# A change to a kernel

A Trainium2 kernel in Tile. Each change is traced through the code before it is run; then its result is given, and at the end why.

## The inputs

From the reference program:

~~~python
D_MODEL = 1024
BATCH = 1
SEQ = 128
DEPTH = 2
DEC_BATCH = 1
DEC_SEQ = 256
PAST_LEN = 128
GRID_W = 64
N_HEADS = 8
QK_NOPE = 64
QK_ROPE = 32
V_HEAD = 64
Q_LORA = 384
KV_LORA = 256
AXIS_ROPE = QK_ROPE // 2
ROPE_THETA = 10000.0
Q_BLOCK = 128
W_CONF = D_MODEL // 4
CONF_K = 31
W_SC = D_MODEL // 4
SC_K = 3
W_FN = D_MODEL // 4
FN_GROUPS = 4
FN_GROUP_W = W_FN // FN_GROUPS
N_BRANCH = 4
FF_HIDDEN = ((8 * D_MODEL // 3 + 255) // 256) * 256
EPS = 1e-6
OFF_QA = 0
OFF_KVA = OFF_QA + Q_LORA
OFF_CONF = OFF_KVA + KV_LORA + QK_ROPE
OFF_SC = OFF_CONF + 2 * W_CONF
OFF_FN = OFF_SC + 3 * W_SC
OFF_GATE = OFF_FN + W_FN
IN_COLS = OFF_GATE + N_BRANCH * D_MODEL
kernel_name = 'hybrid_mla_conv_fourier_diffusion_step'
_drawn_inputs = setup_inputs
def setup_inputs(seed: int = 0) -> dict:
    key = jax.random.key(seed)
    ks = iter(jax.random.split(key, 40))
    def nrm(shape, scale):
        return jax.random.normal(next(ks), shape, jnp.float32) * scale
    def gain(shape):
        return 1.0 + nrm(shape, 0.02)
    d = D_MODEL
    return {
        'x_prompt': nrm((BATCH, SEQ, d), 1.0),
        'x_sample': nrm((DEC_BATCH, DEC_SEQ, d), 1.0),
        'cache_ckv': nrm((DEC_BATCH, DEPTH, PAST_LEN, KV_LORA), 1.0),
        'cache_krope': nrm((DEC_BATCH, DEPTH, PAST_LEN, QK_ROPE), 1.0),
        'c': nrm((DEC_BATCH, d), 1.0),
        'c_ctx': nrm((d,), 1.0),
        'w_ada': nrm((DEPTH, d, 6 * d), 0.5 * d ** -0.5),
        'b_ada': nrm((DEPTH, 6 * d), 0.01),
        'g_norm1': gain((DEPTH, d)),
        'g_norm2': gain((DEPTH, d)),
        'w_in': nrm((DEPTH, d, IN_COLS), d ** -0.5),
        'g_qa': gain((DEPTH, Q_LORA)),
        'w_qb': nrm((DEPTH, Q_LORA, N_HEADS * (QK_NOPE + QK_ROPE)), Q_LORA ** -0.5),
        'g_kva': gain((DEPTH, KV_LORA)),
        'w_kvb': nrm((DEPTH, KV_LORA, N_HEADS * (QK_NOPE + V_HEAD)), KV_LORA ** -0.5),
        'w_o_mla': nrm((DEPTH, N_HEADS * V_HEAD, d), (N_HEADS * V_HEAD) ** -0.5),
        'w_conf_dw': nrm((DEPTH, CONF_K, W_CONF), CONF_K ** -0.5),
        'b_conf_dw': nrm((DEPTH, W_CONF), 0.01),
        'g_conf_ln': gain((DEPTH, W_CONF)),
        'b_conf_ln': nrm((DEPTH, W_CONF), 0.01),
        'w_conf_pw': nrm((DEPTH, W_CONF, d), W_CONF ** -0.5),
        'w_sc_conv': nrm((DEPTH, SC_K, W_SC), SC_K ** -0.5),
        'w_sc_out': nrm((DEPTH, W_SC, d), W_SC ** -0.5),
        'w_fn': nrm((DEPTH, W_FN, d), W_FN ** -0.5),
        'w_out': nrm((DEPTH, d, d), d ** -0.5),
        'w_ffn_gate': nrm((DEPTH, d, FF_HIDDEN), d ** -0.5),
        'w_ffn_up': nrm((DEPTH, d, FF_HIDDEN), d ** -0.5),
        'w_ffn_down': nrm((DEPTH, FF_HIDDEN, d), FF_HIDDEN ** -0.5),
        'g_final': gain((d,)),
    }
def setup_inputs(seed=0):
    import zlib
    import numpy as np
    out = dict(_drawn_inputs(seed))
    spreads = {}
    factors = {'cache_ckv': 5.12,
     'cache_krope': 8.0,
     'b_ada': 3.076,
     'g_norm1': 2.845,
     'g_norm2': 6.742,
     'g_qa': 8.0,
     'g_kva': 7.691,
     'b_conf_dw': 23.988,
     'g_conf_ln': 53.297,
     'b_conf_ln': 182.823,
     'g_final': 20.052}
    for name, (base, spread) in spreads.items():
        noise = np.random.default_rng([zlib.crc32(name.encode()), seed]).standard_normal(out[name].shape)
        drawn = base * np.exp(spread * noise) if base else spread * noise
        out[name] = __import__('jax').numpy.asarray(drawn.astype(out[name].dtype))
    for name, factor in factors.items():
        out[name] = (out[name] * factor).astype(out[name].dtype)
    return out
~~~

## The kernel

This version passes the check below. Parts that the changes do not touch are left out, as marked.

~~~python
from collections import deque
from contextlib import ExitStack
import numpy as np
import concourse.bass as bass
import concourse.tile as tile
from concourse import mybir
from concourse._compat import with_exitstack
from concourse.masks import make_identity
F32 = mybir.dt.float32
F32R = mybir.dt.float32r
AF = mybir.ActivationFunctionType
ALU = mybir.AluOpType
AX = mybir.AxisListType
D = 1024
DEPTH = 2
TP = 128
TS = 256
TT = TP + TS
NH = 8
FF = 2816
EPS = 1e-6
# ... lines 22 to 38 left out
C_P, C_S, C_FOLD = 256, 386, 902
KR_COLS = 640 + np.arange(32)
PP = slice(0, TP)
SS = slice(TP, TT)
# ... lines 43 to 46 left out
    tiles = [t * 128 + np.arange(128) for t in range(5)]
# ... lines 48 to 65 left out
    for tag, c0, tiles in (("fn", 1952, (0, 1)), ("conf", 672, (2, 3))):
# ... lines 67 to 104 left out
def _plan():
    items = [("h", 1, 0, k) for k in range(4)]
    half = deque(("h", 1, 1, k) for k in range(4))
    first = deque(("h", 0, j, k) for j in range(2) for k in range(4))
    bias = deque(("b", k) for k in range(8))
# ... lines 110 to 147 left out
    def get(self):
        return self.free.popleft()
    def put(self, *ts):
        self.free.extend(ts)
class _Stream:
    def __init__(self, nc, ws, plan, raw_p, split_p, on_ada, before_chunk, mid_chunk):
        self.nc, self.ws, self.items = nc, ws, plan
        self.raw_p, self.split_p = raw_p, split_p
# ... lines 156 to 161 left out
        self.raw = {}
# ... lines 163 to 171 left out
    def _first_unread(self):
        i = self.pos
        limit = self.mains[self.n_split] if self.n_split < len(self.mains) else len(self.items)
        while i < len(self.items) and self.items[i][0] == "m" and i < limit:
            i += 1
        return i
    def load(self):
        top = min(self._first_unread() + N_RAW, len(self.items))
        while self.n_dma < top:
            i = self.n_dma
            n = self._width(i)
            t = self.raw_p.tile([128, 1024], F32, name="raw")
            for c in ((0, 512), (512, 1024)) if i == self.mains[0] else ((0, n),):
                self.nc.sync.dma_start(out=t[:, c[0]:c[1]], in_=self.ws[i][:, c[0]:c[1]])
                if i in self.extra:
                    self.extra.pop(i)()
# ... lines 188 to 190 left out
    def _hi(self):
# ... lines 192 to 196 left out
        self.nc.scalar.copy(hi[:, n], r[:, n])
        self.halves[i] = [hi]
    def _split(self, parts=1):
# ... lines 200 to 202 left out
        hi, r, w = self.halves[i][0], self.raw.pop(i), self._width(i)
# ... lines 204 to 211 left out
    def split_first(self):
        r = self.raw.pop(self.mains[0])
# ... lines 214 to 216 left out
        for n in (slice(0, 512), slice(512, 1024)):
            self.nc.scalar.copy(hi[:, n], r[:, n])
# ... lines 219 to 231 left out
    def adas(self, most=99):
        while most and self.pos < len(self.items) and self.items[self.pos][0] != "m":
            most -= 1
            self.load()
            self.on_ada(self.items[self.pos], self.raw.pop(self.pos))
            self.pos += 1
    def chunk(self):
# ... lines 239 to 250 left out
        self.cur = self.halves.pop(self.pos)
        self.blocks = self.items[self.pos][1]
# ... lines 253 to 256 left out
    def block(self, tag, width=1):
        if self.b == self.end:
            self.chunk()
        b = self.b
        assert self.blocks[b][0] == tag, (self.blocks[b][:4], tag)
        self.b += width
        return tuple(t[:, b * 128:(b + width) * 128] for t in self.cur)
class _Tasks:
    def __init__(self):
        self.q = deque()
        self.turn = 0
        self.last = 0
    def add(self, fn, cost=1.0, delay=1, name=None):
        self.q.append((fn, cost, delay, name))
    def first(self, fn, cost=1.0):
        self.q.appendleft((fn, cost, 0, None))
    def run(self, budget):
        self.turn += 1
        fresh = budget >= 0
        while self.q and self.turn >= self.last + self.q[0][2] and (fresh or self.q[0][1] <= budget):
            fn, cost, _, _ = self.q.popleft()
            fn()
            budget -= cost
            fresh = False
            self.last = self.turn
        return budget
    def until(self, name):
        while any(t[3] == name for t in self.q):
            self.q.popleft()[0]()
        self.last = self.turn
@with_exitstack
def kernel_body(ctx: ExitStack, tc: tile.TileContext, ws, xin, vec, cv, cc, kr, wkr, tab_d, dft_d,
# ... lines 289 to 292 left out
    const = ctx.enter_context(tc.tile_pool(name="const", bufs=1))
    raw_p = ctx.enter_context(tc.tile_pool(name="raw_p", bufs=N_RAW))
    split_p = ctx.enter_context(tc.tile_pool(name="split_p", bufs=N_SPLIT))
    act_p = ctx.enter_context(tc.tile_pool(name="act_p", bufs=1))
    soft_p = ctx.enter_context(tc.tile_pool(name="soft_p", bufs=2))
    small = ctx.enter_context(tc.tile_pool(name="small", bufs=8))
    ps_acc = ctx.enter_context(tc.tile_pool(name="ps_acc", bufs=3, space=bass.MemoryType.PSUM))
    ps_s = ctx.enter_context(tc.tile_pool(name="ps_s", bufs=2, space=bass.MemoryType.PSUM))
    ps_t = ctx.enter_context(tc.tile_pool(name="ps_t", bufs=2, space=bass.MemoryType.PSUM))
    ps_a = ctx.enter_context(tc.tile_pool(name="ps_a", bufs=1, space=bass.MemoryType.PSUM))
    F = _Slots(act_p, N_F, [128, 400], F32, "f")
    R = _Slots(act_p, N_R, [128, 386], F32R, "r")
    x = const.tile([128, 8, TT], F32, name="x")
    vecs = const.tile([128, vec.shape[1]], F32, name="vecs")
    tab = const.tile([128, 2, TS], F32, name="tab")
    dft = const.tile([128, C_FOLD + 128], F32, name="dft")
    kr_w = const.tile([128, 8, 32], F32, name="kr_w")
    ident = const.tile([128, 128], F32, name="ident")
# ... lines 311 to 317 stand in the diff
    bias0 = const.tile([128, 8, 2], F32, name="bias0")
    gqa_s = const.tile([128, DEPTH, 3], F32, name="gqa_s")
    dw_h = const.tile([128, DEPTH, 2, 31], F32, name="dw_h")
    ln_h = const.tile([128, 2, DEPTH, 2], F32, name="ln_h")
    kT = const.tile([128, NH, 512], F32, name="kT")
    v_sb = const.tile([128, 4, 512], F32, name="v_sb")
    c_row = kT[:, 0:4, :].rearrange("p a b -> p (a b)")
    junk = kT[:, 4:8, :].rearrange("p a b -> p (a b)")
    cpad = [const.tile([128, 429], F32, name=f"cpad{i}") for i in range(2)]
    spad = [const.tile([128, 387], F32, name=f"spad{i}") for i in range(2)]
    def vv(name, *shape):
        o, n = V0[name]
        a = vecs[:, o:o + n]
        if len(shape) == 2:
            return a.rearrange("p (a b) -> p a b", a=shape[0])
        if len(shape) == 3:
            return a.rearrange("p (a b c) -> p a b c", a=shape[0], b=shape[1])
        return a
    b_ada = vv("b_ada", DEPTH, 6, 8)
    g_norm = {1: vv("g_norm1", DEPTH, 8), 2: vv("g_norm2", DEPTH, 8)}
    g_qa = vv("g_qa", DEPTH, 3)
    g_kva = vv("g_kva", DEPTH, 2)
    w_dw = vv("w_conf_dw", DEPTH, 2, 31)
    b_dw = vv("b_conf_dw", DEPTH, 2)
    g_ln = vv("g_conf_ln", DEPTH, 2)
    b_ln = vv("b_conf_ln", DEPTH, 2)
    w_sc = vv("w_sc_conv", DEPTH, 2, 3)
    g_fin = vv("g_final")
# ... lines 346 to 348 left out
    HALVES = ((PP, 0), (SS, 1))
    def mm(out, lhsT, rhs, start=True, stop=True):
        pe.matmul(out, lhsT=lhsT, rhs=rhs, start=start, stop=stop)
    def mm3(out, w, m, start, stop, n=AT):
        mm(out, w[0], m[0][:, n], start, False)
        mm(out, w[0], m[1][:, n], False, False)
        mm(out, w[1], m[0][:, n], False, stop)
    def tt(out, a, b, op):
        dve.tensor_tensor(out=out, in0=a, in1=b, op=op)
    def ts(out, a, s, op):
        dve.tensor_scalar(out=out, in0=a, scalar1=s, scalar2=None, op0=op)
    def stt(out, a, s, b, op0, op1):
        dve.scalar_tensor_tensor(out=out, in0=a, scalar=s, in1=b, op0=op0, op1=op1)
    def actf(out, a, func, **k):
        act.activation(out=out, in_=a, func=func, **k)
    def tables(name):
        act.preload_act_table_set(name)
    def new_acc():
        return ps_acc.tile([128, 512], F32, name="acc")
    def new_s():
        return ps_s.tile([128, 512], F32, name="sps")
    def new_t():
        return ps_t.tile([128, 512], F32, name="tps")
    def sub_hi(src, hi, lo, n=AT):
        tt(lo[:, n], src, hi[:, n].bitcast(F32), ALU.subtract)
    def split(src, n=AT):
        hi, lo = R.get(), R.get()
        act.copy(hi[:, n], src)
        sub_hi(src, hi, lo, n)
        return hi, lo
    held = []
    def hold(*fns):
        old, held[:] = list(held), fns
        for fn in old:
            fn()
    def split_hi(src, n=AT):
        hi, lo = R.get(), R.get()
        act.copy(hi[:, n], src)
        return (hi, lo), lambda: sub_hi(src, hi, lo, n)
    urgent, tasks, slow, fourier = (_Tasks() for _ in range(4))
    budget = [2.0]
    attn_at, attn_slot = {}, [0]
    ada_ps = [None]
    sh_pad = [None]
    def on_ada(item, raw):
        k = item[-1]
        if item[0] == "d":
            on_row(item, raw)
            return
        if k == 0:
            ada_ps[0] = ps_a.tile([128, 512], F32, name="adaps")
        ps = ada_ps[0]
        if item[0] == "h":
            for e in range(2):
                for j in range(4):
                    mm(ps[32 * j:32 * j + 32, 0:128], silu_c[:, 2 * k + e, :],
                       raw[:, 512 * e + 128 * j:512 * e + 128 * j + 128], k + e == 0, 2 * k + e == 7)
            if k == 3:
                urgent.add(lambda: ada_end(item, ps), 0.5, 0)
# ... lines 408 to 410 left out
        for j in range(4):
            mm(ps[32 * j:32 * j + 32, 0:n], lhsT, raw[:, n * j:n * j + n], k == 0, k == 7)
        if k == 7:
            if item[0] == "b":
                F.put(sh_pad[0])
            urgent.add(lambda: ada_end(item, ps), 0.5, 0)
# ... lines 417 to 421 left out
    def c_rows_tanh():
        actf(junk, c_row, AF.Tanh, scale=0.5)
    def c_rows_silu(r):
        z = c_row[:, r * D:(r + 1) * D]
        stt(z, junk[:, r * D:(r + 1) * D], 1.0, z, ALU.add, ALU.mult)
        rows_ready.append(r)
    def on_row(item, raw):
        _, l, p, t = item
        assert len(rows_ready) == 2
        n_rows[0] += 1
        for r in range(2):
            dve.scalar_tensor_tensor(out=junk[:, 0:D], in0=raw, scalar=0.5, in1=c_row[:, r * D:(r + 1) * D],
                                     op0=ALU.mult, op1=ALU.mult, accum_out=mod[:, l, p, t, r:r + 1])
        if t == 7:
            m = mod[:, l, p]
            tt(m, m, b_ada[:, l, p, :, None].to_broadcast([128, 8, 2]), ALU.add)
            mod_end(l, p, m)
    def mod_end(l, p, m, t=slice(0, 8)):
        if p in (1, 4):
            g = g_norm[1 if p == 1 else 2][:, l, t, None].to_broadcast([128, t.stop - t.start, 2])
            stt(m, m, 1.0, g, ALU.add, ALU.mult)
        elif p == 2:
            ts(m, m, 0.5, ALU.mult)
    def ada_end(item, ps):
# ... lines 446 to 451 left out
        if item[0] == "h":
            _, p, half, _ = item
            t = slice(4 * half, 4 * half + 4)
            dve.transpose(out=tr[:, 0:128], in_=ps[:, 0:128])
            m = mod[:, 0, p, t]
            tt(m, tr[:, 0:128].rearrange("p (t c) -> p t c", c=32)[:, :, 0:2],
               b_ada[:, 0, p, t, None].to_broadcast([128, 4, 2]), ALU.add)
            mod_end(0, p, m, t)
            return
        _, l, p, _ = item
        dve.transpose(out=tr[:, 0:256], in_=ps[:, 0:256])
        m = mod[:, l, p]
        tt(m, tr[:, 0:256].rearrange("p (t c) -> p t c", c=32)[:, :, 0:2],
           b_ada[:, l, p, :, None].to_broadcast([128, 8, 2]), ALU.add)
# ... lines 466 to 469 left out
        pool.memset(t[:, 0:256], 0.0)
        pool.tensor_copy(t[:, 0:256].rearrange("p (k c) -> p k c", c=32)[:, :, 0:2], m)
    def before_chunk():
        urgent.run(9.0)
        for fn in attn_at.get((attn_slot[0], "pe"), ()):
            fn()
    def mid_chunk():
        fourier.run(0.0)
        for fn in attn_at.get((attn_slot[0], "use"), ()):
            fn()
        attn_slot[0] += 1
        left = tasks.run(budget[0])
        if budget[0] >= 0:
            left -= ROW_COST * n_rows[0]
        n_rows[0] = 0
        slow.run(max(left, 0.0) if budget[0] >= 0 else -1.0)
    st = _Stream(nc, ws, plan, raw_p, split_p, on_ada, before_chunk, mid_chunk)
    def proj(tag, hs, out):
        n = len(hs)
        for k in range(n):
            mm3(out, st.block(tag), hs[k], k == 0, k == n - 1)
            st.used()
    def add_sq(src, acc):
        sq = F.get()
        actf(sq[:, AT], src, AF.Square)
        if acc is None:
            return sq
        tt(acc[:, AT], acc[:, AT], sq[:, AT], ALU.add)
        F.put(sq)
        return acc
    def halves(acc, scale=1.0):
        hi, lo = R.get(), R.get()
        actf(hi[:, AT], acc[:, AT], AF.Copy, scale=scale)
        if scale == 1.0:
            sub_hi(acc[:, AT], hi, lo)
        else:
            stt(lo[:, AT], acc[:, AT], scale, hi[:, AT].bitcast(F32), ALU.mult, ALU.subtract)
        F.put(acc)
        return hi, lo
    def mm2(out, w, m, n=AT):
        mm(out, w, m[0][:, n], True, False)
        mm(out, w, m[1][:, n], False, True)
    def rstd_a(m, n, ps):
        mm2(ps[:, AT], ones_r[n], m)
        R.put(*m)
        y, a = F.get(), F.get()
        actf(a[:, AT], ps[:, AT], AF.Ln, bias=eps[:, 0:1])
        actf(y[:, AT], a[:, AT], AF.Exp, scale=-0.5)
        return y, a, ps
    def rstd_b(s):
        y, a, ps = s
        tt(a[:, AT], y[:, AT], y[:, AT], ALU.mult)
        stt(a[:, AT], ps[:, AT], EPS, a[:, AT], ALU.add, ALU.mult)
        dve.tensor_scalar(out=a[:, AT], in0=a[:, AT], scalar1=-0.5, scalar2=1.5, op0=ALU.mult, op1=ALU.add)
        tt(y[:, AT], y[:, AT], a[:, AT], ALU.mult)
# ... lines 525 to 530 stand in the diff
        for n, j in HALVES:
            ts(dst[:, n], src[:, n], A[:, o, j:j + 1], ALU.mult)
    def x_done(o, l, which):
        xv = x[:, o, :]
        if o == 0:
            tables("natural_log_exp_and_others")
        if which is None:
            norm["ss"] = add_sq(xv, norm.get("ss"))
            ts(xv, xv, g_fin[:, o:o + 1], ALU.mult)
            return
        A, B = mods(l, which)
        xa = F.get()
        scale_x(o, xv, xa, A)
        (hi, lo), low = split_hi(xa[:, AT])
# ... lines 545 to 547 left out
        if l == 1 and which == 1:
            pool.tensor_copy(xa[:, TT:TT + 2], B[:, o, :])
        norm["xa", o] = xa
        norm["xs", o] = (hi, lo)
        sq = F.get()
        actf(sq[:, AT], xv, AF.Square)
        def add():
            if o == 0:
                norm["ss"] = sq
            else:
                tt(norm["ss"][:, AT], norm["ss"][:, AT], sq[:, AT], ALU.add)
                F.put(sq)
        hold(low, add)
        if o == 7:
            hold()
            norm["ss"] = halves(norm["ss"])
    def h_hi(k, B):
        hi = R.get()
        for n, j in HALVES:
            actf(hi[:, n], norm["xa", k][:, n], AF.Identity, bias=B[:, k, j:j + 1])
        return hi, R.get()
    def h_lo(k, B, hi, lo):
        t = norm.pop(("xa", k))
        for n, j in HALVES:
            stt(lo[:, n], t[:, n], B[:, k, j:j + 1], hi[:, n].bitcast(F32), ALU.add, ALU.subtract)
# ... lines 573 to 577 left out
    def finish(i, rstd, eng):
        t = norm["xa", i]
        eng.tensor_tensor(out=t[:, AT], in0=t[:, AT], in1=rstd[:, AT], op=ALU.mult)
    def rope_products(g, ps, w2):
        for j in range(4):
            mm(ps[32 * j:32 * j + 32, w2], kr_w[:, 4 * g + j, :], norm["xa", 4 * g + j][:, w2], g == 0, g == 1)
    def outer_psum():
        return [new_acc() for _ in range(3)] + [new_s() for _ in range(2)] + [new_t()]
    def k_outer(l, which, evac):
        ps = outer_psum()
# ... lines 588 to 591 left out
        for k in range(6):
            for t in range(n_t):
                mm3(ps[t][:, w2], st.block("ko"), norm["xs", k], k == 0, False, w2)
                st.used()
                if (k, t) == (1, 3):
                    state = rstd_a(norm.pop("ss"), 1024, new_t())
                elif (k, t) == (2, 0):
                    rstd = rstd_b(state)
            R.put(*norm.pop(("xs", k)))
# ... lines 601 to 607 left out
        for t in range(n_t):
            for k in (6, 7):
                mm3(ps[t][:, w2], st.block("ko"), norm["xs", k], False, k == 7, w2)
                st.used()
# ... lines 612 to 614 left out
        for k in (6, 7):
            R.put(*norm.pop(("xs", k)))
# ... lines 617 to 620 left out
    def first_outer(lat, fn):
        ps = outer_psum()
        A, B = mods(0, 1)
        w0 = []
        def first_products(t):
            m = norm["xs", 0]
            w0.append(st.block("ko"))
            mm(ps[t][:, AT], w0[t][0], m[0][:, AT], True, False)
            if t == 4:
                for i in range(5):
                    mm(ps[i][:, AT], w0[i][0], m[1][:, AT], False, False)
                for i in range(5):
                    mm(ps[i][:, AT], w0[i][1], m[0][:, AT], False, False)
        def raw(ps):
            u = F.get()
            act.copy(u[:, AT], ps[:, AT])
            return u
        for k in range(6):
            for t in range(5):
                if k == 0:
                    first_products(t)
                else:
                    mm3(ps[t][:, AT], st.block("ko"), norm["xs", k], False, False)
                st.used()
                if t == 0:
                    first_prep(k)
                if (k, t) == (3, 2):
                    st.adas()
                    urgent.run(9.0)
                    prep(4)
                    prep(5)
                    st.split_next()
        st.split_next()
        kr_ps = ps[5]
        for t in range(5):
            for k in (6, 7):
                mm3(ps[t][:, AT], st.block("ko"), norm["xs", k], False, k == 7)
                st.used()
            lat[t] = raw(ps[t])
            if t == 3:
                norm["ss"] = halves(norm["ss"])
        st.split_next()
        for i in range(4, 8):
            norm["xa", i] = F.get()
            for n, j in HALVES:
                pool.tensor_scalar(out=norm["xa", i][:, n], in0=x[:, i, n], scalar1=A[:, i, j:j + 1], scalar2=None,
                                   op0=ALU.mult)
        ps = [new_acc() for _ in range(2)]
        h = []
        for k in range(8):
            xs = norm.pop(("xs", k))
            for t in range(2):
                mm3(ps[t][:, AT], st.block("fn"), xs, k == 0, k == 7)
                st.used()
            R.put(*xs)
            st.adas(FN_ADA[k])
            if k == 0:
                rstd = rstd_b(rstd_a(norm.pop("ss"), 1024, new_t()))
            elif k == 2:
                urgent.run(9.0)
                for i in range(4, 8):
                    finish(i, rstd, pool)
                for i in range(4):
                    t = norm["xa", i] = F.get()
                    for n, j in HALVES:
                        stt(t[:, n], x[:, i, n], A[:, i, j:j + 1], rstd[:, n], ALU.mult, ALU.mult)
# ... lines 687 to 690 left out
        for t in range(2):
            fn.append(raw(ps[t]))
        yield h
        urgent.run(9.0)
# ... lines 695 to 698 left out
        for u in [lat[t] for t in range(5)] + fn:
# ... lines 700 to 702 left out
    def bias_of(ps):
        b = small.tile([128, 2], F32, name="bias")
# ... lines 705 to 707 left out
    def load_ctx(l):
        rows_ready.clear()
        nc.sync.dma_start(out=kT[64:96, :, TP:2 * TP], in_=kr[l][:, None, :].to_broadcast([32, NH, TP]))
        ctx_in[l] = F.get()
        nc.sync.dma_start(out=ctx_in[l][:, 0:256], in_=cc[l])
    def start():
        act.dma_start(out=vecs, in_=vec)
        def load_x(a, b):
            for k in range(a, b):
                nc.sync.dma_start(out=x[:, k, :], in_=xin[:, k, :])
        def consts():
            load_ctx(0)
            nc.sync.dma_start(out=tab, in_=tab_d)
            nc.sync.dma_start(out=dft, in_=dft_d)
        for i, a, b in ((4, 0, 2), (5, 2, 4), (8, 4, 5), (11, 5, 8)):
            st.extra[i] = lambda a=a, b=b: load_x(a, b)
        st.extra[14] = lambda: nc.sync.dma_start(out=kr_w, in_=wkr[0])
        st.extra[30] = consts
# ... lines 726 to 731 stand in the diff
        make_identity(nc, ident)
        for t in cpad + spad:
            pool.memset(t, 0.0)
        z, th = c_tmp[:, 0], c_tmp[:, 1]
        ts(z, c_in, 0.5, ALU.mult)
        actf(th, z, AF.Tanh)
        stt(silu_c[:, :, 0:2], th, 1.0, z, ALU.add, ALU.mult)
        tables("natural_log_exp_and_others")
        ts(gqa_s, g_qa, float(96.0 ** -0.5), ALU.mult)
        ts(dw_h, w_dw, 0.5, ALU.mult)
        ts(ln_h[:, 0], g_ln, 0.5, ALU.mult)
        ts(ln_h[:, 1], b_ln, 0.5, ALU.mult)
        warm_ps = new_t()
        warm(warm_ps, 8)
        for _ in range(4):
            st.adas(1)
        warm(warm_ps, 4)
        st.load()
        w = st.split_first()
        next(w)
        urgent.run(9.0)
        prep(0)
        for _ in w:
            pass
    def first_prep(k):
        for fn in FIRST_PREP[k].split():
            if fn == "w":
                st.split_next()
            else:
                (prep if fn[0] == "p" else square)(int(fn[1]))
    def warm(ps, n):
        for _ in range(n):
            mm(ps[:, 0:128], ones[1024], ones[1024])
    def prep(o):
        A = mod[:, 0, 1]
        hi, lo = norm["xs", o] = R.get(), R.get()
        for n, j in HALVES:
            actf(hi[:, n], x[:, o, n], AF.Copy, scale=A[:, o, j:j + 1])
        for n, j in HALVES:
            stt(lo[:, n], x[:, o, n], A[:, o, j:j + 1], hi[:, n].bitcast(F32), ALU.mult, ALU.subtract)
    def square(o):
        sq = F.get()
        actf(sq[:, AT], x[:, o, :], AF.Square)
        if o == 0:
            norm["ss"] = sq
        else:
            acc = norm["ss"]
            pool.tensor_tensor(out=acc[:, AT], in0=acc[:, AT], in1=sq[:, AT], op=ALU.add)
            F.put(sq)
    def mixers(l):
# ... lines 782 to 786 left out
        def add_bias(u, b):
            for n, j in HALVES:
                ts(u[:, n], u[:, n], b[:, j:j + 1], ALU.add)
        def evac_first(t, ps, rstd):
            u = F.get()
            lat[t] = u
            if t == 5:
                act.copy(u[:, 0:TT + 2], ps[:, 0:TT + 2])
                return
            tt(u[:, AT], ps[:, AT], rstd[:, AT], ALU.mult)
            lat_b.append(bias_of(ps))
        fn = []
        if l:
            h = k_outer(l, 1, evac_first)
        else:
            more_h = first_outer(lat, fn)
# ... lines 803 to 805 left out
        def lat_sq():
            n = slice(0, TT + 2 if l else TT)
            if l == 0:
                act.copy(fold_r, dft[:, C_FOLD:C_FOLD + 128])
            nrm["k"] = split(lat[5][:, n], n)
            for key, ks in (("q", (0, 1, 2)), ("c", (3, 4))):
                for k in ks:
                    sq = F.get()
                    for n, j in HALVES:
                        actf(sq[:, n], lat[k][:, n], AF.Square, bias=lat_b[k][:, j:j + 1])
                    if key in nrm:
                        tt(nrm[key][:, AT], nrm[key][:, AT], sq[:, AT], ALU.add)
                        F.put(sq)
                    else:
                        nrm[key] = sq
            nrm["q"] = halves(nrm["q"], 256.0 / 384.0)
# ... lines 822 to 841 stand in the diff
            mm(ps[:, 0:65], a[:, 0:128], dft[:, C_P:C_P + 65])
            mm(ps[:, 65:130], a[:, 128:256], dft[:, C_P + 65:C_P + 130])
            for e in range(2):
                for t in range(2):
# ... lines 846 to 856 stand in the diff
                tt(t[:, o + n + 1:o + 2 * n], even[:, n - 1:0:-1], odd[:, n - 1:0:-1], ALU.add)
            F.put(u)
            d_f.append(t)
        def d_split(i):
# ... lines 861 to 872 stand in the diff
            if l == 0:
                for t in range(2):
                    add_bias(fn[t], bias0[:, 6 + t])
                four_tasks()
        def key_fold():
            u = lat[5]
            n = TT + 2 if l else TT
            ps = new_s()
            mm2(ps[:, 0:n], fold_r, nrm["k"], slice(0, n))
            R.put(*nrm.pop("k"))
            b = bias_of(ps) if l else lat_b[5]
            for n, j in HALVES:
                actf(u[:, n], ps[:, n], AF.Identity, bias=b[:, j:j + 1])
        def lat_rstd_a():
            tables("natural_log_exp_and_others")
            nrm["q"] = rstd_a(nrm["q"], 256, new_t())
            nrm["c"] = rstd_a(nrm["c"], 256, new_t())
# ... lines 890 to 892 left out
        def lat_scale():
            for k in range(5):
                u = lat[k]
                g, r = (gqa_s[:, l, k:k + 1], nrm["q"]) if k < 3 else (g_kva[:, l, k - 3:k - 2], nrm["c"])
                stt(u[:, AT], u[:, AT], g, r[:, AT], ALU.mult, ALU.mult)
            F.put(nrm["q"], nrm["c"])
            for k in range(2):
                pool.dma_start(out=out_ckv[l][:, k, :], in_=lat[3 + k][:, PP])
            for k in range(3):
                hi = R.get()
                act.copy(hi[:, AT], lat[k][:, AT])
                qn.append((hi, R.get()))
            for k in range(2):
                u = lat[3 + k]
                hi, lo = R.get(), R.get()
                act.copy(hi[:, 0:TS], u[:, SS])
                ckv_s.append((hi, lo))
                hi, lo = R.get(), R.get()
                act.copy(hi[:, 0:TP], u[:, PP])
                act.copy(hi[:, TP:2 * TP], ctx_in[l][:, k * TP:(k + 1) * TP])
                ckv_pc.append((hi, lo))
        def lat_lo():
            for k in range(3):
                sub_hi(lat[k][:, AT], *qn[k])
            for k in range(2):
                u = lat[3 + k]
                sub_hi(u[:, SS], *ckv_s[k], slice(0, TS))
                sub_hi(u[:, PP], *ckv_pc[k], slice(0, TP))
                sub_hi(ctx_in[l][:, k * TP:(k + 1) * TP], *ckv_pc[k], slice(TP, 2 * TP))
            F.put(ctx_in[l], *(lat[k] for k in range(5)))
        def key_rope():
            u = lat[5]
            act.copy(kT[64:96, 0, PP], u[64:96, PP])
            rt = F.get()
            tt(rt[64:96, SS], u[96:128, SS], tab[96:128, 1, :], ALU.mult)
            tt(kT[64:96, 0, 256:512], u[64:96, SS], tab[64:96, 0, :], ALU.mult)
            tt(kT[64:96, 0, 256:512], kT[64:96, 0, 256:512], rt[64:96, SS], ALU.add)
            F.put(u, rt)
            pool.dma_start(out=out_kr[l], in_=kT[64:96, 0, PP])
        def key_rope_all():
            act.copy(kT[64:96, 1:NH, PP], kT[64:96, 0:1, PP].to_broadcast([32, NH - 1, TP]))
            act.copy(kT[64:96, 1:NH, 256:512], kT[64:96, 0:1, 256:512].to_broadcast([32, NH - 1, TS]))
        def lat_tasks():
            tasks.add(lat_sq, 1.5)
            tasks.add(lat_rstd_a, 0.0, 2)
            tasks.add(lat_bias, 1.0, 0)
            tasks.add(key_fold, 0.0, 0)
            tasks.add(lat_rstd_b, 3.3)
            tasks.add(lat_scale, 2.4, 0)
            tasks.add(lat_lo, 2.8)
            tasks.add(key_rope, 1.1, 1)
            tasks.add(key_rope_all, 0.0, 1, "lat")
        if l:
            lat_tasks()
        if l:
            pair = [new_acc() for _ in range(2)]
            for k in range(8):
                for ps in pair:
                    mm3(ps[:, AT], st.block("fn"), h[k], k == 0, k == 7)
                    st.used()
            for ps in pair:
                u = F.get()
                act.copy(u[:, AT], ps[:, AT])
                fn.append(u)
            four_tasks()
        th = []
        pair = [new_acc() for _ in range(2)]
        for k in range(8):
            for ps in pair:
                mm3(ps[:, AT], st.block("conf"), h[k], k == 0, k == 7)
                st.used()
# ... lines 964 to 967 left out
        for ps in pair:
            t = F.get()
            actf(t[:, AT], ps[:, AT], AF.Tanh, scale=0.5)
            th.append(t)
        co = []
        for i in range(2):
            ps = new_acc()
            proj("conf", h, ps[:, AT])
            stt(cpad[i][:, 15:143], th[i][:, PP], 1.0, ps[:, PP], ALU.add, ALU.mult)
            stt(cpad[i][:, 158:414], th[i][:, SS], 1.0, ps[:, SS], ALU.add, ALU.mult)
            F.put(th[i])
        def tap(i, j):
# ... lines 980 to 985 left out
            else:
                stt(o[:, 0:399], cpad[i][:, j:j + 399], dw_h[:, l, i, j:j + 1], o[:, 0:399],
# ... lines 988 to 993 left out
        for i in range(2):
            ps = new_acc()
            proj("sc", h, ps[:, AT])
            g = F.get()
            act.copy(g[:, AT], ps[:, AT])
            ps = new_acc()
            proj("sc", h, ps[:, AT])
            tt(spad[i][:, 1:129], ps[:, PP], g[:, PP], ALU.mult)
            tt(spad[i][:, 130:386], ps[:, SS], g[:, SS], ALU.mult)
            ps = new_acc()
            proj("sc", h, ps[:, AT])
            act.copy(g[:, AT], ps[:, AT])
            gb.append(g)
        def sc_conv(i):
            s = F.get()
            ts(s[:, 0:385], spad[i][:, 0:385], w_sc[:, l, i, 0:1], ALU.mult)
            for j in (1, 2):
                stt(s[:, 0:385], spad[i][:, j:j + 385], w_sc[:, l, i, j:j + 1], s[:, 0:385],
# ... lines 1012 to 1047 left out
        def ln_rstd_b():
# ... lines 1049 to 1052 left out
            for i in range(2):
                z = ln[i]
                actf(z[:, AT], z[:, AT], AF.Identity, scale=ln_h[:, 0, l, i:i + 1],
                     bias=ln_h[:, 1, l, i:i + 1])
# ... lines 1057 to 1149 left out
        def values(pr):
            ps = new_acc()
            for j in range(-1, 3):
                for e in range(2):
# ... lines 1154 to 1159 left out
                    else:
                        mm(ps[row, SS], lhsT, pT[:, 256 * j:256 * j + 256], j == 0, j == 2)
# ... lines 1162 to 1165 left out
        ps = [new_acc(), new_acc(), new_t(), new_t()]
        for k in range(2):
            w = st.block("v", 4)
            for t in range(4):
                m = (ckv_pc if t < 2 else ckv_s)[k]
                c = slice(128 * (t % 2), 128 * (t % 2) + 128)
                mm(ps[t], m[0][:, c], w[0], k == 0, False)
                mm(ps[t], m[0][:, c], w[1], False, False)
                mm(ps[t], m[1][:, c], w[0], False, k == 1)
            st.used()
        for t in range(4):
            (dve.tensor_copy if t % 2 else act.copy)(v_sb[:, t, :], ps[t])
        attn_at.clear()
        attn_slot[0] = 0
        def at(slot, kind, fn, *a):
            attn_at.setdefault((slot, kind), []).append(lambda: fn(*a))
# ... lines 1182 to 1197 left out
        for i in range(2):
            fourier.add(lambda i=i: d_split(i), 0.5, 0, "d")
        for i in range(2):
            tasks.add(lambda i=i: sc_split(i), 0.5, 0, "c")
        slow.add(ln_mean, 0.0, 2)
        slow.add(ln_center, 1.4)
        slow.add(ln_sq, 0.5, 0)
        slow.add(ln_rstd_a, 0.0, 2)
        slow.add(ln_rstd_b, 2.6)
        slow.add(ln_silu, 2.0, 1, "b")
        macc = [None] * 8
        budget[0] = GATE_BUDGET
        def gate():
            ps = new_acc()
            proj("gate", h, ps[:, AT])
            t = F.get()
            actf(t[:, AT], ps[:, AT], AF.Tanh, scale=0.5)
            return t
        merged = []
        for (br, _, _, lag), name, src in zip(BRANCHES, "dcab", (d_in, c_in2, o_in, b_in)):
            th = deque()
            for o in range(8 + lag):
# ... lines 1220 to 1227 left out
                if o == 0:
                    tasks.until(name)
                    fourier.until(name)
                    slow.until(name)
                ps = new_acc()
                proj("y", src, ps[:, AT])
                t = th.popleft()
                stt(t[:, AT], t[:, AT], 1.0, ps[:, AT], ALU.add, ALU.mult)
                if name == "d":
                    macc[o] = t
                elif name != "b":
                    tt(macc[o][:, AT], macc[o][:, AT], t[:, AT], ALU.add)
                    F.put(t)
                else:
                    tt(t[:, AT], t[:, AT], macc[o][:, AT], ALU.add)
# ... lines 1243 to 1250 left out
        for o in range(8):
            ps = new_acc()
# ... lines 1253 to 1256 left out
            x_update(o, ps, mod[:, l, 2])
            x_done(o, l, 2)
    def x_update(o, ps, g):
        for n, j in HALVES:
            stt(x[:, o, n], ps[:, n], g[:, o, j:j + 1], x[:, o, n], ALU.mult, ALU.add)
    def ffn(l):
        hid = {}
        first = {}
        def evac_gu(t, ps, rstd):
            b = bias_of(ps)
            u = F.get()
            tt(u[:, AT], ps[:, AT], rstd[:, AT], ALU.mult)
            first[t] = (u, b)
            if t % 2 == 0:
                for n, j in HALVES:
                    actf(u[:, n], u[:, n], AF.Silu, bias=b[:, j:j + 1])
        def first_mul(i):
            s, (u, b) = first[2 * i][0], first[2 * i + 1]
            for n, j in HALVES:
                stt(u[:, n], u[:, n], b[:, j:j + 1], s[:, n], ALU.add, ALU.mult)
            F.put(s)
        def first_split(i):
            u = first[2 * i + 1][0]
            hid[i] = split(u[:, AT])
# ... lines 1281 to 1283 left out
        for i in range(3):
            tasks.add(lambda i=i: first_mul(i), 0.7)
            tasks.add(lambda i=i: first_split(i), 0.5, 0, "hid")
        for n_third, (a, b) in enumerate(THIRDS):
            for t in range(max(a, 3), b):
                ps = new_acc()
                proj("gu", h, ps[:, AT])
                s = F.get()
                actf(s[:, AT], ps[:, AT], AF.Silu)
                ps = new_acc()
                proj("gu", h, ps[:, AT])
                tt(s[:, AT], s[:, AT], ps[:, AT], ALU.mult)
                if t == 21:
                    for r in h:
                        R.put(*r)
                hid[t], low = split_hi(s[:, AT])
# ... lines 1300 to 1368 stand in the diff
            mixers(l)
            ffn(l)
def _vec_layout():
    sizes = [("c", 16), ("b_ada", DEPTH * 48), ("g_norm1", DEPTH * 8), ("g_norm2", DEPTH * 8),
             ("g_qa", DEPTH * 3), ("g_kva", DEPTH * 2), ("w_conf_dw", DEPTH * 62), ("b_conf_dw", DEPTH * 2),
             ("g_conf_ln", DEPTH * 2), ("b_conf_ln", DEPTH * 2), ("w_sc_conv", DEPTH * 6), ("g_final", 8)]
    out, o = {}, 0
    for n, s in sizes:
        out[n] = (o, s)
        o += s
    return out
def _tables():
    inv = (np.float32(10000.0) ** (-np.arange(0, 16, 2, dtype=np.float32) / np.float32(16))).astype(np.float32)
    pos = np.arange(TS)
# ... lines 1383 to 1397 left out
    dft = np.concatenate([c64, s64, c128[:, :65], s128[:, :65], c256[:128], c256[128:], s256[:128], s256[128:],
                          fold], axis=1)
    return tab, dft.astype(np.float32)
def _layout(inp):
    a = {k: np.asarray(v) for k, v in inp.items()}
    ws = []
    for it in _plan():
# ... lines 1405 to 1407 left out
        elif it[0] == "h":
            _, p, half, k = it
            w = a["w_ada"][0][k * 256:(k + 1) * 256, p * D + half * 512:p * D + (half + 1) * 512]
            ws.append(w.reshape(2, 128, 4, 4, 32).transpose(1, 0, 3, 2, 4).reshape(128, 1024))
        elif it[0] == "d":
            _, l, p, t = it
            ws.append(a["w_ada"][l][:, p * D + t * 128:p * D + (t + 1) * 128].T)
        elif it[0] == "a":
            _, l, p, k = it
            w = a["w_ada"][l][k * 128:(k + 1) * 128, p * D:(p + 1) * D]
            ws.append(w.reshape(128, 8, 4, 32).transpose(0, 2, 1, 3).reshape(128, 1024))
        else:
            w = np.concatenate([a[w][l][k * 128:(k + 1) * 128][:, cols] for _, w, l, k, cols in it[1]], axis=1)
            ws.append(np.pad(w, ((0, 0), (0, 1024 - w.shape[1]))))
    ws = np.ascontiguousarray(np.stack(ws))
    def feat(m):
        m = m.reshape(m.shape[:-1] + (m.shape[-1] // 128, 128))
# ... lines 1425 to 1435 left out
    cc = np.ascontiguousarray(feat(a["cache_ckv"][0]).transpose(1, 0, 3, 2).reshape(DEPTH, 128, 256))
    kr = np.ascontiguousarray(a["cache_krope"][0].transpose(0, 2, 1))
    wkr = np.ascontiguousarray(a["w_in"][:, :, KR_COLS].reshape(DEPTH, 8, 128, 32).transpose(0, 2, 1, 3))
    tab, dft = _tables()
    cv = np.ascontiguousarray(np.stack([a["c_ctx"], a["c"][0]]))
    return {"ws": ws, "xin": xin, "vec": vec, "cv": cv, "cc": cc, "kr": kr, "wkr": wkr, "tab": tab, "dft": dft}
_OUTS = [(128, 8, TT), (DEPTH, 128, 2, TP), (DEPTH, 32, TP)]
def kernel(**inputs):
# ... lines 1444 to 1448 left out
    for name, a in _layout(inputs).items():
        arrays[f"in_{name}"] = a
        args.append(nc.dram_tensor(f"in_{name}", a.shape, mybir.dt.from_np(a.dtype), kind="ExternalInput").ap())
    for i, shape in enumerate(_OUTS):
        args.append(nc.dram_tensor(f"out_{i}", shape, F32, kind="ExternalOutput").ap())
# ... lines 1454 to 1458 left out
    ckv = np.ascontiguousarray(ockv.transpose(0, 3, 2, 1).reshape(DEPTH, TP, 256))
    krope = np.ascontiguousarray(okr.transpose(0, 2, 1))
    return y[None, :TP], y[None, TP:], ckv[None], krope[None]
~~~

## The check

Each version is built for the chip and then run in the instruction-level simulator with its race detector on. The run must end, and the outputs must be finite and agree with the reference within bounds. A version can fail by a data race, a semaphore race, a deadlock, NaN or inf, wrong values, a read of memory that it has not written, or a refusal by the build. The simulator fills memory that was never written with NaN and refuses most reads of bytes that still belong to an earlier tile. Tile gives a tile its slot at its first write; tiles of one tag take their slots in the order in which the code first writes them, while other ready work may be reordered; a deadlock over slots is found when the kernel is built.

## Change 1, to the kernel above

~~~diff
--- before.py
+++ after.py
@@ -311,7 +311,7 @@
     ones = {n: const.tile([128, 128], F32, name=f"ones{n}") for n in (1024, 256)}
     ones_r = {n: const.tile([128, 128], F32R, name=f"onesr{n}") for n in (1024, 256)}
     fold_r = const.tile([128, 128], F32R, name="fold_r")
-    eps = const.tile([128, 1], F32, name="eps")
+    eps, eps_h = (const.tile([128, 1], F32, name=n) for n in ("eps", "eps_h"))
     silu_c = const.tile([128, 8, 32], F32, name="silu_c")
     c_tmp = const.tile([128, 2, 8, 2], F32, name="c_tmp")
     mod = const.tile([128, DEPTH, 6, 8, 2], F32, name="mod")
@@ -525,6 +525,7 @@
         F.put(a)
         return y
     norm = {}
+    tail = []
     def mods(l, which):
         return (mod[:, l, 1], mod[:, l, 0]) if which == 1 else (mod[:, l, 4], mod[:, l, 3])
     def scale_x(o, src, dst, A):
@@ -726,6 +727,7 @@
         st.load()
         dve.memset(silu_c, 0.0)
         dve.memset(eps, EPS)
+        dve.memset(eps_h, -0.5 * EPS)
         for n, t in ones.items():
             dve.memset(t, 1.0 / n)
             dve.tensor_copy(ones_r[n], t)
@@ -822,20 +824,19 @@
             nrm["c"] = halves(nrm["c"])
         d_f, d_in = [], []
         four = {}
-        def four1(t):
-            if t:
-                ps = four["ps"]
-                for i in range(2):
-                    a = F.get()
-                    act.copy(a[:, 0:256], ps[:, 256 * i:256 * i + 256])
-                    four[t - 1, i] = a
-            if t < 3:
-                ps = new_s()
+        def four1():
+            four["ps"] = [new_s(), new_s(), new_t()]
+            for t, ps in enumerate(four["ps"]):
                 for i in range(2):
                     mm(ps[:, 256 * i:256 * i + 256], fn[i][:, t * 128:(t + 1) * 128], dft[:, 0:256])
-                four["ps"] = ps
-            else:
+        def four_copy(t):
+            if t == 0:
                 F.put(*fn)
+            for i in range(2):
+                if t == 0:
+                    four["a", i] = soft_p.tile([128, 896], F32, name="p")
+                a = four[t, i] = four["a", i][:, 256 * t:256 * t + 256]
+                act.copy(a, four["ps"][t][:, 256 * i:256 * i + 256])
         def four2(i):
             ps = new_s()
             a = four[0, i]
@@ -846,11 +847,10 @@
                     c = C_S + 129 * (2 * e + t)
                     mm(ps[:, 130 + 129 * e:259 + 129 * e], four[1 + t, i][:, 128 * e:128 * e + 128],
                        dft[:, c:c + 129], t == 0, t == 1)
-            F.put(*(four[t, i] for t in range(3)))
-            four["ps"] = ps
-        def four3():
+            four["ps"][i] = ps
+        def four3(i):
             t, u = F.get(), F.get()
-            act.copy(u[:, 0:388], four["ps"][:, 0:388])
+            act.copy(u[:, 0:388], four["ps"][i][:, 0:388])
             for o, p, n in ((0, 0, 64), (TP, 130, 128)):
                 even, odd = u[:, p:p + n + 1], u[:, p + n + 1:p + 2 * n + 2]
                 tt(t[:, o:o + n + 1], even, odd, ALU.subtract)
@@ -861,12 +861,12 @@
             d_in.append(split(d_f[i][:, AT]))
             F.put(d_f[i])
         def four_tasks():
-            for t in range(4):
-                fourier.add(lambda t=t: four1(t), 0.0)
-            fourier.add(lambda: four2(0), 0.0)
-            fourier.add(four3, 0.0)
-            fourier.add(lambda: four2(1), 0.0, 0)
-            fourier.add(four3, 0.0)
+            fourier.add(four1, 0.0)
+            fourier.add(lambda: (four_copy(0), four_copy(1)), 0.0)
+            fourier.add(lambda: four_copy(2), 0.0)
+            fourier.add(lambda: (four2(0), four2(1)), 0.0)
+            for i in range(2):
+                fourier.add(lambda i=i: four3(i), 0.0)
         def lat_bias():
             for t in range(5):
                 add_bias(lat[t], lat_b[t])
@@ -1300,69 +1300,53 @@
                 hold(low, lambda s=s: F.put(s))
             tasks.until("hid")
             hold()
-            last = n_third == 2 and l + 1 == DEPTH
             for o in range(8):
-                if last and o == 7:
-                    return last_tile([st.block("dn") for _ in range(a, b)], [hid.pop(k) for k in range(a, b)],
-                                     mod[:, l, 5])
                 ps = new_acc()
                 for k in range(a, b):
                     mm3(ps[:, AT], st.block("dn"), hid[k], k == a, k == b - 1)
                     st.used()
+                    if l + 1 == DEPTH and (o, k) == (7, FF // 128 - 4):
+                        for n, j in HALVES:
+                            tail.append(new_s())
+                            mm(tail[j][:, n], ones[1024], norm["ss"][:, n], True, False)
                 if o == 7:
                     for k in range(a, b):
                         R.put(*hid.pop(k))
+                if n_third == 2 and l + 1 == DEPTH and o == 7:
+                    return last_tile(ps, mod[:, l, 5])
                 x_update(o, ps, mod[:, l, 5])
                 if n_third == 2:
                     x_done(o, l + 1, 1 if l + 1 < DEPTH else None)
-    def last_tile(w, hid, g):
+    def last_tile(ps, g):
         sq, y, v = F.get(), F.get(), F.get()
-        n_k = len(w)
-        acc = [new_acc(), new_acc()]
-        sums = [new_s(), new_s()]
-        def products(j, ks):
-            n = HALVES[j][0]
-            for k in ks:
-                mm3(acc[j][:, n], w[k], hid[k], k == 0, k == n_k - 1, n)
-        def update(j):
-            n = HALVES[j][0]
-            stt(x[:, 7, n], acc[j][:, n], g[:, 7, j:j + 1], x[:, 7, n], ALU.mult, ALU.add)
+        for n, j in HALVES:
+            stt(x[:, 7, n], ps[:, n], g[:, 7, j:j + 1], x[:, 7, n], ALU.mult, ALU.add)
             actf(sq[:, n], x[:, 7, n], AF.Square)
-        def total(j):
-            n = HALVES[j][0]
-            mm(sums[j][:, n], ones[1024], norm["ss"][:, n], True, False)
-            mm(sums[j][:, n], ones[1024], sq[:, n], False, True)
-        def guess(j):
-            n = HALVES[j][0]
-            actf(y[:, n], sums[j][:, n], AF.Ln, bias=eps[:, 0:1])
+            mm(tail[j][:, n], ones[1024], sq[:, n], False, True)
+        ts(x[:, 7, :], x[:, 7, :], g_fin[:, 7:8], ALU.mult)
+        for n, j in HALVES:
+            actf(y[:, n], tail[j][:, n], AF.Ln, bias=eps[:, 0:1])
+            if j == 0:
+                dve.tensor_scalar(out=v[:, n], in0=tail[j][:, n], scalar1=EPS, scalar2=-0.5, op0=ALU.add,
+                                  op1=ALU.mult)
             actf(y[:, n], y[:, n], AF.Exp, scale=-0.5)
-            dve.tensor_scalar(out=v[:, n], in0=sums[j][:, n], scalar1=EPS, scalar2=-0.5, op0=ALU.add, op1=ALU.mult)
-        def newton(j):
-            n = HALVES[j][0]
+        actf(v[:, SS], tail[1][:, SS], AF.Identity, scale=-0.5, bias=eps_h[:, 0:1])
+        def newton(n):
             tt(sq[:, n], y[:, n], y[:, n], ALU.mult)
             tt(v[:, n], v[:, n], sq[:, n], ALU.mult)
             stt(y[:, n], v[:, n], 1.5, y[:, n], ALU.add, ALU.mult)
-        def write(queue, j, a, b):
-            n = HALVES[j][0]
+        def write(eng, queue, a, b, n):
             xa = x[:, a:b, n]
-            tt(xa, xa, y[:, None, n].to_broadcast(list(xa.shape)), ALU.mult)
+            eng.tensor_tensor(out=xa, in0=xa, in1=y[:, None, n].to_broadcast(list(xa.shape)), op=ALU.mult)
             queue.dma_start(out=out_x[:, a:b, n], in_=xa)
-        products(0, range(n_k))
-        update(0)
-        ts(x[:, 7, PP], x[:, 7, PP], g_fin[:, 7:8], ALU.mult)
-        products(1, range(2))
-        total(0)
-        guess(0)
-        newton(0)
-        products(1, range(2, n_k))
-        update(1)
-        write(nc.sync, 0, 0, 8)
-        total(1)
-        ts(x[:, 7, SS], x[:, 7, SS], g_fin[:, 7:8], ALU.mult)
-        guess(1)
-        newton(1)
-        for queue, a, b in ((nc.sync, 0, 1), (nc.scalar, 1, 3), (nc.sync, 3, 5), (nc.scalar, 5, 7), (nc.sync, 7, 8)):
-            write(queue, 1, a, b)
+        newton(PP)
+        write(dve, nc.sync, 0, 4, PP)
+        write(pool, nc.scalar, 4, 8, PP)
+        newton(SS)
+        write(dve, nc.sync, 0, 2, SS)
+        write(pool, nc.scalar, 6, 8, SS)
+        write(dve, nc.sync, 2, 4, SS)
+        write(dve, nc.scalar, 4, 6, SS)
     with tc.manual_schedule():
         start()
         for l in range(DEPTH):
~~~

### Trace

1. The hunks in order.
   - `eps_h`: a new [128,1] const, filled by `dve.memset(eps_h, -0.5 * EPS)` in `start`.
   - `tail = []`: a Python list for two PSUM tiles.
   - `four1`: one task now writes three PSUM tiles, `[new_s(), new_s(), new_t()]`. `four_copy(t)` copies them into two `soft_p` tiles of tag `p`, in place of six `F` slots.
   - `four2(i)` stores its own PSUM tile, and `four3(i)` reads it.
   - `four_tasks`: six Fourier tasks replace eight.
   - FFN tail: the last `dn` tile runs whole (384 columns). `tail` takes two `ps_s` tiles at k = 18. `last_tile` is rewritten, with some final multiplies on `pool`.

2. Does `eps_h` have a writer before its read? The memset is in `start`, ahead of both layers, and the only read is the final `actf(v[:, SS], ..., scale=-0.5, bias=eps_h[:, 0:1])`. It yields -0.5*sum - 0.5*EPS, the value the DVE line gives for the other half as (sum + EPS)*-0.5. Sound.

3. The last tile. In the last third k runs to 21, and `FF // 128 - 4` = 18. At o = 7, `x_done(6, ...)` has already added its square to `norm["ss"]`, since the `which is None` path calls `add_sq` at once. `tail[0]` and `tail[1]` are separate `ps_s` tiles, hence separate banks from the open `acc` group. Each gets start=True once and then `sq` with stop=True. The Trainium skill's PSUM page limits the clearing by a first matmul to its own bank and quadrants, so the `dn` partial sum survives. `x[:, 7]` is squared before `ts(x[:, 7, :], ..., g_fin)`, and Tile orders that write after the read. `v` is written for PP by DVE and for SS by ACT before `newton` reads it. The `pool` multiplies touch SBUF only. The writes cover 0:4 and 4:8 for PP, and 0:2, 6:8, 2:4, 4:6 for SS: all eight tiles in each half.

4. Fourier data. The copies fill columns 0:256, 256:512 and 512:768 of a 896-wide tile, in bounds. `four2` reads `four[0, i]` and `four[1 + t, i]` up to t = 1, so all three slices have been written. `F.put(*fn)` in `four_copy(0)` follows every matmul that reads `fn`. Values and indices agree.

5. Could the two `p` tiles block attention? They are held from the second Fourier task to the fourth, about three chunks. Conf and sc take 32 + 48 blocks, ten chunks, before the attention section. In layer 1, where `four_tasks` is called before conf, that is ample. The attention lines that take `p` are left out.

6. PSUM slots: `ps_s` has 2 and `ps_t` has 2. Which other tasks use them near `four1`? `lat_rstd_a` takes `new_t()` twice, and those are read until `rstd_b` (`stt(a, ps, EPS, ...)`). `key_fold` takes one `new_s()`. So the order of turns matters, and `mid_chunk` runs `fourier.run(0.0)` before `tasks.run(budget[0])`.

7. Layer 0. `lat_bias` calls `four_tasks`. At turn T, `lat_rstd_a` (cost 0), `lat_bias` (cost 1) and `key_fold` (delay 0) fit a budget of 2. At T+1, `four1` comes first and its `new_t` waits for a slot still held by the q or c sums. `lat_rstd_b`, with delay 1 and first in the queue, follows in the same `mid_chunk`. Its DVE work needs only the sums and the Ln and Exp results, all already issued, so PE waits for DVE and DVE is free to proceed. The `key_fold` bank is released by an ACT instruction already ahead. No cycle in this layer.

8. Layer 1. `if l: lat_tasks()` stands before the `fn` products, and `four_tasks()` after them. The `fn` loop takes 8 * 2 = 16 blocks. With 8 blocks a chunk (1024/128), that is two `chunk()` calls at any alignment.
   - Turn 1: `lat_sq` runs (fresh, delay 1 met).
   - Turn 2: `lat_rstd_a` has delay 2, and turn 2 < 1 + 2, so nothing runs.
   - `four_tasks()` is called.
   - Turn 3, at the first `conf` chunk: `fourier.run` issues `four1`, then `tasks.run` issues `lat_rstd_a`, `lat_bias` and `key_fold`.

   The inner lines of `chunk()` and the line that sets the budget in force here are left out. The count assumes one `mid_chunk` per chunk and a nonnegative budget.

9. Slots in that third turn.
   - `four1`: s0, s1 and one t, call it tA.
   - `rstd_a(q, new_t())`: tB.
   - `rstd_a(c, new_t())`: a third t tile. It needs tA, released by `four_copy(2)` two turns later, or tB, released by the `rstd_b` of q one turn later.
   - `key_fold`'s `new_s()`: a third s tile. s0 and s1 are read only by `four_copy(0)` and `four_copy(1)`, one turn later.

   The earlier version held one s tile here, leaving the second s for `key_fold` and both t tiles for q and c. It fitted exactly.

10. Is the wait circular, or only a stall as in step 7? Follow `key_fold`. PE: `mm2(ps, fold_r, ...)` waits for s0 or s1. Those are freed by `act.copy(a, four["ps"][t]...)` in `four_copy`, on ACT. ACT's earlier instruction in the code is `key_fold`'s own `actf(u[:, n], ps[:, n], AF.Identity, ...)`, which reads that very matmul's result. The Trainium skill describes ScalarE's queue as strict FIFO, so, if the written order is kept, ACT cannot pass it. PE waits for ACT and ACT waits for PE.

    The c sum closes the same way through tA: its `actf(a, ps, AF.Ln)` sits before `four_copy(2)` on ACT.

11. Could reordering undo it? `four_copy(0)` has its operands ready, and a scheduler free to hoist it over `key_fold`'s activation would break the circle. The body runs under `tc.manual_schedule()`, which by its name keeps the written order. What it allows is not visible. This is the main uncertainty, together with the unseen budget.

12. `four2(0)` and `four2(1)` later hold both s tiles until `four3` in the next two turns. Their readers are ACT copies with no competing `new_s` in the printed tasks there, so that place adds no separate fault.

13. Weighing. The tail, the constants, the ranges and the Fourier arithmetic hold. The fault met first is the slot circle in layer 1: `four1` takes both `ps_s` banks and one `ps_t` bank just before `lat_rstd_a` and `key_fold` ask for two t and one s, while the freeing copies come after the readers on ACT. The forecast is a deadlock over slots, found at build.

Verdict before the run: it deadlocks (chance of passing: 27 in 100).

### Result

The version deadlocked.

~~~text
DeadlockException: Deadlock detected!
Tile raw_6668 (needed by I-6669, InstDMACopy from kernel.py::185) is waiting for a slot of tag 'raw' (without tag= or offset=, a tile's tag is its name) of pool 'raw_p' (bufs=7); all of that tag's slots are held by raw_6323, raw_6370, raw_6412, raw_6469, raw_6518, raw_6567, raw_6601.
Tile tps_6632 (needed by I-6633, InstMatmult from kernel.py::351) is waiting for a slot of tag 'tps' (without tag= or offset=, a tile's tag is its name) of pool 'ps_t' (bufs=2); all of that tag's slots are held by tps_6619, tps_6627.
If the tiles on a line above must be live at the same time, raise bufs= for their tag or give some of them another tag.
  line 1438, in kernel: with _tile.TileContext(nc) as tc:
~~~

## Trying a fix

Steps 9 and 10 found this fault. `tps_6619` belongs to `four1`, `tps_6627` to the q sum, and the refused `tps_6632` to the c sum. Layer 1 needs `four1` queued behind `lat_rstd_a`, as layer 0 has it; the `raw_6668` wait follows from the stall.

~~~diff
--- before.py
+++ after.py
@@ -874,5 +874,5 @@
                 for t in range(2):
                     add_bias(fn[t], bias0[:, 6 + t])
-                four_tasks()
+            four_tasks()
         def key_fold():
             u = lat[5]
@@ -955,5 +955,4 @@
                 act.copy(u[:, AT], ps[:, AT])
                 fn.append(u)
-            four_tasks()
         th = []
         pair = [new_acc() for _ in range(2)]
~~~

`fn` is full when `lat_bias` runs, since the failing order already puts `lat_rstd_a` after the old call. `four1` then comes one turn later, when its `new_t` waits only for DVE work of `lat_rstd_b`, and the `key_fold` bank is released by earlier instructions. The Fourier tasks end about one turn later, likely still before attention takes its `p` tiles. A hidden tail fault or an unseen user of `ps_t` remains the risk. Chance of passing: 82 in 100.

The patched version passed the check.

The run confirms that queueing `four1` from `lat_bias` in both layers builds and passes in the simulator; the patched version was not run on a chip. The patch cures the fault. It gives up the one-turn-earlier Fourier start that layer 1 already had before the change, and keeps every part of the change itself. The forecast's "waits only for DVE work of `lat_rstd_b`" rests on left-out lines, and the run tested no hunk alone.

## Why change 1 failed

The rule that decides the case is two slots per tag (`bufs=2` in the code) together with the written order, which `tc.manual_schedule()` keeps on each engine. Where the written order is kept and no other slot of the tag can come free, an instruction that frees a slot must not stand behind one that waits for it.

Before the change, each transform in `four1` took one `new_s()` and no `new_t()`. That left both `ps_t` slots to the q and c sums.

On a chip. The build stops while the instructions are being ordered, so no program exists and nothing reaches a chip.

The trace in hindsight. The forecast of a deadlock was right. Steps 8 and 9 decided it: `four1` ahead of `lat_rstd_a` in one turn, and three `ps_t` tiles for two slots.

Step 10 leads with `key_fold` and its third `ps_s` tile, but the message shows PE stopped earlier, at the c sum's matmul. The step's second paragraph is the reported circle. It closes tA only; tB, named in step 9, is not closed there, and what holds it likely rests on left-out lines.

The result settles step 11's doubt, since no reordering undid the circle, and it fits the turn count that step 8 assumed. The pass of the patched version bears out steps 7 and 12: layer 0's order is now used in both layers, and `four2` still takes both `ps_s` tiles in one turn. Steps 2 to 4 found no fault in the tail or the Fourier values, and none showed.

To carry over. When a queued task is changed to hold more PSUM tiles across turns, list, in issue order within each turn, the tiles that the other queues take from the same tag. Then check that each instruction whose completion frees the slot, be it a copy or another last reader, stands ahead, on its in-order engine, of any instruction that waits, directly or through another engine's blocked instruction, for that slot.
